# Attention steps on the tensor engine: query broadcasts and key/value row transposes regrouped with the sample-maximum transpose and the attention product

A Trainium2 kernel in raw Bass, reviewed for correctness before it was run.

## The reference

~~~python
import jax, jax.numpy as jnp
from jax import lax
import numpy as np
D_MODEL = 2048
BATCH = 1
SEQ = 512
DEPTH = 1
DEC_BATCH = 8
DEC_SEQ = 1
PAST_LEN = 2048
PAGE_SIZE = 128
D_ATT = D_MODEL // 2
D_LRU = D_MODEL - D_ATT
HEAD_DIM = 128
N_ATT_HEADS = D_ATT // HEAD_DIM
N_LRU_BLOCKS = 8
LRU_BLOCK = D_LRU // N_LRU_BLOCKS
CONV_W = 4
LRU_C = 8.0
D_FF = 4 * D_MODEL
Q_BLOCK = 128
D_IN_COLS = 3 * D_ATT + N_ATT_HEADS + 2 * D_LRU
EPS = 1e-6
NEG_INF = -1e30
kernel_name = 'hymba_rglru_fox_decode_step'
def rms_norm(x, g):
    xf = x.astype(jnp.float32)
    y = xf * lax.rsqrt(jnp.mean(xf * xf, axis=-1, keepdims=True) + EPS)
    return (y * g.astype(jnp.float32)).astype(x.dtype)
def causal_conv(x, buf, w, b):
    T = x.shape[1]
    xp = jnp.concatenate([buf.astype(x.dtype), x], axis=1)
    out = b
    for j in range(CONV_W):
        out = out + w[j] * xp[:, j:j + T]
    return out.astype(x.dtype), xp[:, T:]
def rg_lru(x, h0, wa, ba, wx, bx, lam):
    B, T, _ = x.shape
    xb = x.reshape(B, T, N_LRU_BLOCKS, LRU_BLOCK)
    r = jax.nn.sigmoid((jnp.einsum('btnc,ncd->btnd', xb, wa).reshape(B, T, D_LRU) + ba).astype(jnp.float32))
    i = jax.nn.sigmoid((jnp.einsum('btnc,ncd->btnd', xb, wx).reshape(B, T, D_LRU) + bx).astype(jnp.float32))
    log_a = -LRU_C * r * jax.nn.softplus(-lam.astype(jnp.float32))
    a = jnp.exp(log_a)
    b_in = jnp.sqrt(-jnp.expm1(2.0 * log_a)) * i * x.astype(jnp.float32)
    def step(h, ab):
        a_t, b_t = ab
        h = a_t * h + b_t
        return h, h
    h_T, hs = lax.scan(step, h0.astype(jnp.float32), (a.swapaxes(0, 1), b_in.swapaxes(0, 1)))
    return hs.swapaxes(0, 1).astype(x.dtype), h_T.astype(x.dtype)
def fox_block(q_blk, q_pos, Fq, k_all, v_all, Fk, k_pos):
    s = jnp.einsum('bqhd,bkhd->bhqk', q_blk.astype(jnp.float32), k_all.astype(jnp.float32)) * (HEAD_DIM ** -0.5)
    s = s + (Fq.transpose(0, 2, 1)[:, :, :, None] - Fk.transpose(0, 2, 1)[:, :, None, :])
    mask = k_pos[None, :] <= q_pos[:, None]
    s = jnp.where(mask[None, None], s, NEG_INF)
    p = jax.nn.softmax(s, axis=-1)
    return jnp.einsum('bhqk,bkhd->bqhd', p, v_all.astype(jnp.float32))
def forgetting_attention(q, k_all, v_all, logf_all, n_past):
    B, Tq = q.shape[0], q.shape[1]
    Tk = k_all.shape[1]
    F = jnp.cumsum(logf_all.astype(jnp.float32), axis=1)
    Fq = F[:, n_past:]
    k_pos = jnp.arange(Tk)
    q_pos = n_past + jnp.arange(Tq)
    qb = Q_BLOCK if Tq % Q_BLOCK == 0 else Tq
    nb = Tq // qb
    qs = q.reshape(B, nb, qb, N_ATT_HEADS, HEAD_DIM).swapaxes(0, 1)
    Fqs = Fq.reshape(B, nb, qb, N_ATT_HEADS).swapaxes(0, 1)
    qps = q_pos.reshape(nb, qb)
    out = lax.map(lambda a: fox_block(a[0], a[2], a[1], k_all, v_all, F, k_pos), (qs, Fqs, qps))
    return out.swapaxes(0, 1).reshape(B, Tq, D_ATT).astype(q.dtype)
def hybrid_layer(x, past_k, past_v, past_logf, conv_buf, h0,
                 g_mix, w_in, b_f, w_conv, b_conv, w_gate_a, b_gate_a, w_gate_x, b_gate_x,
                 lru_lambda, g_att_out, g_lru_out, w_out, g_ffn, w_up, w_down):
    B, T, _ = x.shape
    xn = rms_norm(x, g_mix)
    z = jnp.einsum('btd,dc->btc', xn, w_in)
    cuts = [D_ATT, 2 * D_ATT, 3 * D_ATT, 3 * D_ATT + N_ATT_HEADS, 3 * D_ATT + N_ATT_HEADS + D_LRU]
    q, k, v, f_logit, xl, gl = jnp.split(z, cuts, axis=-1)
    q = q.reshape(B, T, N_ATT_HEADS, HEAD_DIM)
    k = k.reshape(B, T, N_ATT_HEADS, HEAD_DIM)
    v = v.reshape(B, T, N_ATT_HEADS, HEAD_DIM)
    logf = jax.nn.log_sigmoid((f_logit + b_f).astype(jnp.float32)).astype(x.dtype)
    if past_k is None:
        n_past = 0
        k_all, v_all, logf_all = k, v, logf
    else:
        n_past = past_k.shape[1]
        k_all = jnp.concatenate([past_k.astype(k.dtype), k], axis=1)
        v_all = jnp.concatenate([past_v.astype(v.dtype), v], axis=1)
        logf_all = jnp.concatenate([past_logf.astype(logf.dtype), logf], axis=1)
    att = forgetting_attention(q, k_all, v_all, logf_all, n_past)
    xc, new_buf = causal_conv(xl, conv_buf, w_conv, b_conv)
    hs, h_T = rg_lru(xc, h0, w_gate_a, b_gate_a, w_gate_x, b_gate_x, lru_lambda)
    lru = jax.nn.gelu(gl) * hs
    mix = jnp.concatenate([rms_norm(att, g_att_out), rms_norm(lru, g_lru_out)], axis=-1)
    x = x + jnp.einsum('btc,cd->btd', mix, w_out)
    hf = jnp.einsum('btd,df->btf', rms_norm(x, g_ffn), w_up)
    x = x + jnp.einsum('btf,fd->btd', jnp.square(jax.nn.relu(hf)), w_down)
    return x, k, v, logf, new_buf, h_T
def setup_inputs(seed: int = 0) -> dict:
    key = jax.random.key(seed)
    ks = jax.random.split(key, 32)
    n_pages = PAST_LEN // PAGE_SIZE
    n_used = DEC_BATCH * n_pages
    n_pool = (n_used * 5) // 4
    f32 = jnp.float32
    def nrm(k, shape, scale):
        return jax.random.normal(k, shape, f32) * scale
    x_prompt = nrm(ks[0], (BATCH, SEQ, D_MODEL), 1.0)
    x_sample = nrm(ks[1], (DEC_BATCH, DEC_SEQ, D_MODEL), 1.0)
    cache_k = nrm(ks[2], (DEPTH, n_pool, PAGE_SIZE, N_ATT_HEADS, HEAD_DIM), 1.0)
    cache_v = nrm(ks[3], (DEPTH, n_pool, PAGE_SIZE, N_ATT_HEADS, HEAD_DIM), 1.0)
    cache_logf = jax.nn.log_sigmoid(3.0 + nrm(ks[4], (DEPTH, n_pool, PAGE_SIZE, N_ATT_HEADS), 0.5))
    state_conv = nrm(ks[5], (DEPTH, DEC_BATCH, CONV_W - 1, D_LRU), 1.0)
    state_h = nrm(ks[6], (DEPTH, DEC_BATCH, D_LRU), 0.5)
    page_table = jax.random.permutation(ks[7], n_pool)[:n_used].reshape(DEC_BATCH, n_pages).astype(jnp.int32)
    g_mix = 1.0 + nrm(ks[8], (DEPTH, D_MODEL), 0.02)
    w_in = nrm(ks[9], (DEPTH, D_MODEL, D_IN_COLS), D_MODEL ** -0.5)
    b_f = 3.0 + nrm(ks[10], (DEPTH, N_ATT_HEADS), 0.3)
    w_conv = nrm(ks[11], (DEPTH, CONV_W, D_LRU), CONV_W ** -0.5)
    b_conv = nrm(ks[12], (DEPTH, D_LRU), 0.02)
    w_gate_a = nrm(ks[13], (DEPTH, N_LRU_BLOCKS, LRU_BLOCK, LRU_BLOCK), LRU_BLOCK ** -0.5)
    b_gate_a = nrm(ks[14], (DEPTH, D_LRU), 0.02)
    w_gate_x = nrm(ks[15], (DEPTH, N_LRU_BLOCKS, LRU_BLOCK, LRU_BLOCK), LRU_BLOCK ** -0.5)
    b_gate_x = nrm(ks[16], (DEPTH, D_LRU), 0.02)
    a_c = jax.random.uniform(ks[17], (DEPTH, D_LRU), f32, 0.9, 0.999)
    s = a_c ** (1.0 / LRU_C)
    lru_lambda = jnp.log(s) - jnp.log1p(-s)
    g_att_out = 1.0 + nrm(ks[18], (DEPTH, D_ATT), 0.02)
    g_lru_out = 1.0 + nrm(ks[19], (DEPTH, D_LRU), 0.02)
    w_out = nrm(ks[20], (DEPTH, D_ATT + D_LRU, D_MODEL), (D_ATT + D_LRU) ** -0.5)
    g_ffn = 1.0 + nrm(ks[21], (DEPTH, D_MODEL), 0.02)
    w_up = nrm(ks[22], (DEPTH, D_MODEL, D_FF), D_MODEL ** -0.5)
    w_down = nrm(ks[23], (DEPTH, D_FF, D_MODEL), D_FF ** -0.5)
    g_final = 1.0 + nrm(ks[24], (D_MODEL,), 0.02)
    return {'x_prompt': x_prompt, 'x_sample': x_sample, 'cache_k': cache_k, 'cache_v': cache_v,
            'cache_logf': cache_logf, 'state_conv': state_conv, 'state_h': state_h,
            'page_table': page_table, 'g_mix': g_mix, 'w_in': w_in, 'b_f': b_f,
            'w_conv': w_conv, 'b_conv': b_conv, 'w_gate_a': w_gate_a, 'b_gate_a': b_gate_a,
            'w_gate_x': w_gate_x, 'b_gate_x': b_gate_x, 'lru_lambda': lru_lambda,
            'g_att_out': g_att_out, 'g_lru_out': g_lru_out, 'w_out': w_out, 'g_ffn': g_ffn,
            'w_up': w_up, 'w_down': w_down, 'g_final': g_final}
def reference(x_prompt, x_sample, cache_k, cache_v, cache_logf, state_conv, state_h, page_table,
              g_mix, w_in, b_f, w_conv, b_conv, w_gate_a, b_gate_a, w_gate_x, b_gate_x,
              lru_lambda, g_att_out, g_lru_out, w_out, g_ffn, w_up, w_down, g_final):
    n_pages = page_table.shape[1]
    past_len = n_pages * cache_k.shape[2]
    xp, xs = x_prompt, x_sample
    pk, pv, pf, pc, ph = [], [], [], [], []
    sk, sv, sf, sc, sh = [], [], [], [], []
    for l in range(DEPTH):
        w = (g_mix[l], w_in[l], b_f[l], w_conv[l], b_conv[l], w_gate_a[l], b_gate_a[l],
             w_gate_x[l], b_gate_x[l], lru_lambda[l], g_att_out[l], g_lru_out[l], w_out[l],
             g_ffn[l], w_up[l], w_down[l])
        zero_buf = jnp.zeros((xp.shape[0], CONV_W - 1, D_LRU), xp.dtype)
        zero_h = jnp.zeros((xp.shape[0], D_LRU), xp.dtype)
        xp, k1, v1, f1, c1, h1 = hybrid_layer(xp, None, None, None, zero_buf, zero_h, *w)
        dec_b = xs.shape[0]
        past_k = cache_k[l][page_table].reshape(dec_b, past_len, N_ATT_HEADS, HEAD_DIM)
        past_v = cache_v[l][page_table].reshape(dec_b, past_len, N_ATT_HEADS, HEAD_DIM)
        past_f = cache_logf[l][page_table].reshape(dec_b, past_len, N_ATT_HEADS)
        xs, k2, v2, f2, c2, h2 = hybrid_layer(xs, past_k, past_v, past_f, state_conv[l], state_h[l], *w)
        pk.append(k1); pv.append(v1); pf.append(f1); pc.append(c1); ph.append(h1)
        sk.append(k2); sv.append(v2); sf.append(f2); sc.append(c2); sh.append(h2)
    y_prompt = rms_norm(xp, g_final)
    y_sample = rms_norm(xs, g_final)
    return (y_prompt, y_sample,
            jnp.stack(pk), jnp.stack(pv), jnp.stack(pf), jnp.stack(pc), jnp.stack(ph),
            jnp.stack(sk), jnp.stack(sv), jnp.stack(sf), jnp.stack(sc), jnp.stack(sh))
_drawn_inputs = setup_inputs
def setup_inputs(seed=0):
    import zlib
    import numpy as np
    out = dict(_drawn_inputs(seed))
    spreads = {}
    factors = {'b_gate_a': 8.0,
     'b_gate_x': 7.28,
     'g_att_out': 5.419,
     'g_lru_out': 5.305,
     'g_ffn': 3.652,
     'g_final': 2.783}
    for name, (base, spread) in spreads.items():
        noise = np.random.default_rng([zlib.crc32(name.encode()), seed]).standard_normal(out[name].shape)
        drawn = base * np.exp(spread * noise) if base else spread * noise
        out[name] = __import__('jax').numpy.asarray(drawn.astype(out[name].dtype))
    for name, factor in factors.items():
        out[name] = (out[name] * factor).astype(out[name].dtype)
    return out
~~~

## The kernel before

This version passed the check below.

Parts that the change does not touch are left out, as marked.

~~~python
from contextlib import ExitStack
import concourse.bass as bass
from concourse import mybir
F32 = mybir.dt.float32
F32R = mybir.dt.float32r
I32 = mybir.dt.int32
U32 = mybir.dt.uint32
ALU = mybir.AluOpType
ACT = mybir.ActivationFunctionType
AX = mybir.AxisListType
P = 128
EPS = 1e-6
NEG = -1e30
LRU_C = 8.0
def hymba_step(nc, x_prompt, x_sample, cache_k, cache_v, cache_logf, state_conv, state_h, page_table,
               g_mix, w_in, b_f, w_conv, b_conv, w_gate_a, b_gate_a, w_gate_x, b_gate_x, lru_lambda,
               g_att_out, g_lru_out, w_out, g_ffn, w_up, w_down, g_final,
               y_prompt, y_sample, new_k_p, new_v_p, new_f_p, new_conv_p, new_h_p,
               new_k_s, new_v_s, new_f_s, new_conv_s, new_h_s):
    SEQ, D = x_prompt.shape[1], x_prompt.shape[2]
    NB = x_sample.shape[0]
    T = SEQ + NB
    HT = T // 2
    HB = SEQ - HT
    KD = D // P
    NH, HD = cache_k.shape[3], cache_k.shape[4]
    DA = NH * HD
    NL = (D - DA) // P
    NPG = page_table.shape[1]
    FF = w_up.shape[2]
    CW = w_conv.shape[1]
    TT = SEQ // P
    SCALE = float(HD) ** -0.5
    CH = 8
    CF = 4
    NC = FF // P // CF
    NKS, NVS = 4, 4
    NHH = NH // 2
    VQ = P // NHH
# ... lines 40 to 46 left out
    COL_F, COL_X, COL_G = 3 * DA, 3 * DA + NH, 3 * DA + NH + NL * P
    U_Q, U_L = 0, NH
    U_O = U_L + 4 * NH
    U_F = U_O + KD
    U_A = U_O + CH
    T_F = U_O + 2 * KD
    KB = KD // 2
    PROD = 7
    UPS, DOWNS = PROD * CF // 2, KD // 2
    OPS = UPS + DOWNS
    SLOT = tuple(i % 3 for i in range(UPS)) + (2, 0, 1, 2, 1, 0, 1, 2)
    NB_RAW = 6
    BLOCKS = ((2, 1, 0, 3), (0, 4, 5, 2))
    DOWN_BLOCK = (3, 1, 2, 0, 2, 1, 0, 3)
    LOADS = tuple(b[r] for b in BLOCKS for r in (0, 2, 1, 3, 0)) + DOWN_BLOCK
    PER_CHUNK = [LOADS.count(b) for b in range(NB_RAW)]
    PER_DOWN = [DOWN_BLOCK.count(b) for b in range(NB_RAW)]
    R_CONV, R_BCONV = 0, CW * NL
    R_BA, R_BX, R_LAM = R_BCONV + NL, R_BCONV + 2 * NL, R_BCONV + 3 * NL
    R_GATT, R_GLRU = R_LAM + NL, R_LAM + 2 * NL
    R_GMIX = R_GLRU + NL
    R_GFFN, R_GFIN = R_GMIX + KD, R_GMIX + 2 * KD
    assert R_GFIN + KD == P
    xT_spill = nc.dram_tensor("xT_spill", [P, KD, T], F32, kind="Internal").ap()
    with ExitStack() as ctx:
        def sb(name, shape, dt=F32, scope=ctx):
            return scope.enter_context(nc.sbuf_tensor(name, shape, dt))
        def sem(name):
            return ctx.enter_context(nc.semaphore(name))
        PS = ctx.enter_context(nc.psum_tensor("PS", [P, 8, 512], F32))
        row_scope = ExitStack()
        sb("A_heads", [P, KD - 2, T], scope=row_scope)
        QROW = sb("QROW", [P, T], F32R, row_scope)
        FROW = sb("FROW", [P, T], F32R, row_scope)
        row_scope.close()
        A = sb("A", [P, KD, T])
        RAW = sb("RAW", [P, 2, 2048])
# ... lines 84 to 88 left out
        TMP = [TMP0, TMP1]
        tmp_scope.close()
        WH = [sb(f"WH{s}", [P, 2048], F32R) for s in (1, 0)][::-1]
        WL = [sb(f"WL{s}", [P, 2048], F32R) for s in (1, 0)][::-1]
# ... lines 93 to 95 left out
        PRM = sb("PRM", [P, P])
        first_scope, mix_scope, ffn_scope, x_scope = ExitStack(), ExitStack(), ExitStack(), ExitStack()
        XH = sb("XH", [P, KD, T], F32R, x_scope)
        XLF = sb("XLF", [P, KD, T], scope=tmp_scope)
        tmp_scope.close()
        XL = sb("XL", [P, KD, T], F32R, x_scope)
        loop_scope = ExitStack()
        PGT = sb("PGT", [1, NB * NPG], I32, loop_scope)
        SUF = sb("SUF", [P, NH, NB, NPG], scope=loop_scope)
        maskneg = sb("maskneg", [P, P], F32R, loop_scope)
        SEL = sb("SEL", [P, 2, NH], scope=loop_scope)
        SELQ = sb("SELQ", [P, 2], F32R, loop_scope)
        SELF = sb("SELF", [P, 1], F32R, loop_scope)
        FT = sb("FT", [P, TT, NH], scope=loop_scope)
        LS = sb("LS", [P, TT + 2, NH], scope=loop_scope)
        CPOS = sb("CPOS", [P, NL], scope=loop_scope)
        CNEG = sb("CNEG", [P, NL], scope=loop_scope)
        H0 = sb("H0", [P, NL, NB], scope=loop_scope)
        CST = sb("CST", [P, NL, NB * (CW - 1)], scope=loop_scope)
        XT = sb("XT", [P, TT, D], scope=first_scope)
        XS = sb("XS", [NB, D], scope=first_scope)
        PRW = sb("PRW", [P, P], scope=first_scope)
        first_scope.close()
        sb("rows_setup", [P, 6240], scope=first_scope)
        XN = sb("XN", [P, KD, T], scope=first_scope)
        RS0 = sb("RS0", [P, T], scope=first_scope)
        DG = sb("DG", [P, TT, P], scope=first_scope)
        DGS = sb("DGS", [NB, NB], scope=first_scope)
        MS0 = sb("MS0", [P, TT + 1], scope=first_scope)
        RK0 = sb("RK0", [P, TT + 1], scope=first_scope)
        FW = sb("FW", [P, KD, NH], scope=first_scope)
        FG = sb("FG", [P, KD, NH], scope=first_scope)
        BF = sb("BF", [P, 1], scope=first_scope)
        first_scope.close()
        LG = sb("LG", [P, P, NH], scope=first_scope)
        LT = sb("LT", [P, NH, P], scope=first_scope)
        MT = sb("MT", [P, NH, P], scope=first_scope)
        SHW = sb("SHW", [NB, NL * P], scope=first_scope)
        SCW = sb("SCW", [NB * (CW - 1), NL * P], scope=first_scope)
        YH = sb("YH", [P, T], scope=first_scope)
        FOLD = sb("FOLD", [P, NH], scope=first_scope)
        IDX = sb("IDX", [P, 1], U32, first_scope)
        TOT = sb("TOT", [P, NH], scope=first_scope)
# ... lines 139 to 141 left out
        YF = sb("YF", [P, TT + 2, NH], scope=first_scope)
        Z0, Z1, Z2 = (sb(f"Z{n}", [P, TT + 2, NH], scope=first_scope) for n in range(3))
        first_scope.close()
        KR = sb("KR", [P, NKS, NH * HD], scope=mix_scope)
        VR = sb("VR", [P, NVS, NH * HD], scope=mix_scope)
        PP = sb("PP", [P, NH, NPG], scope=mix_scope)
        VOS = sb("VOS", [P, 2, HD], scope=mix_scope)
        DEN = sb("DEN", [P, NH, NB], scope=mix_scope)
        PVS = sb("PVS", [P, NH, NB], scope=mix_scope)
        QB = sb("QB", [P, NH * HD], scope=mix_scope)
        GW = sb("GW", [P, 2, P], scope=mix_scope)
# ... lines 153 to 156 left out
        PR = sb("PR", [P, 1280], scope=mix_scope)
        vT = PR[:, 0:SEQ]
        FLAST = sb("FLAST", [P, SEQ], F32R, tmp_scope)
        tmp_scope.close()
        PT = sb("PT", [P, 1280], scope=mix_scope)
        XC = sb("XC", [P, T], scope=mix_scope)
        XW = sb("XW", [P, CW - 1 + SEQ + NB * CW], scope=mix_scope)
        SC = sb("SC", [P, NH, NPG], scope=mix_scope)
        SHF = sb("SHF", [P, NH, NPG], scope=mix_scope)
        KS = sb("KS", [P, NH, NB], scope=mix_scope)
        VS = sb("VS", [P, NH, NB], scope=mix_scope)
        MX = sb("MX", [P, NH, NB], scope=mix_scope)
        M8 = sb("M8", [P, NH], scope=mix_scope)
        MR = sb("MR", [NH, 1], scope=mix_scope)
        MD = sb("MD", [NH, NH], scope=mix_scope)
        NM = sb("NM", [P, TT], scope=mix_scope)
        NMS = sb("NMS", [P, TT], scope=mix_scope)
        SUMS = sb("SUMS", [P, TT], scope=mix_scope)
        RSUM = sb("RSUM", [P, TT], scope=mix_scope)
        HALL = sb("HALL", [P, 1 + NB, NL], scope=mix_scope)
        CVALL = sb("CVALL", [P, (1 + NB) * (CW - 1), NL], scope=mix_scope)
# ... lines 178 to 180 left out
        SSL, SSA, RSL, RSA, NMEAN, TA, TB = (kr[:, n * T:(n + 1) * T] for n in range(7))
        NSQ = [XW[:, 0:T], XC[:, 0:T]]
        NXR = 3
        XR = [vr[:, 2 * NH * HD + n * T:2 * NH * HD + (n + 1) * T] for n in range(NXR)]
        QS, MG, MQ = (QB[:, 512 + 64 * n:576 + 64 * n].rearrange("p (h b) -> p h b", h=NH) for n in range(3))
        KROW, VROW = VR[0:NB, 0, :], VR[0:NB, 1, :]
        TXF = sb("TXF", [P, 6, KB * HT], scope=ffn_scope)
        HHF = sb("HHF", [P, CF, T], scope=ffn_scope)
        HF = sb("HF", [P, CF, T], scope=ffn_scope)
        ffn_scope.close()
        TX = sb("TX", [P, 6, KB * HT], F32R, ffn_scope)
        HH = sb("HH", [P, CF, T], F32R, ffn_scope)
        HL = sb("HL", [P, CF, T], F32R, ffn_scope)
        RS = sb("RS", [P, T], scope=ffn_scope)
        MS = sb("MS", [P, TT + 1], scope=ffn_scope)
        RK = sb("RK", [P, TT + 1], scope=ffn_scope)
        ffn_scope.close()
        TH = [TX[:, 2 * n, :].rearrange("p (k t) -> p k t", k=KB) for n in range(3)]
        TL = [TX[:, 2 * n + 1, :].rearrange("p (k t) -> p k t", k=KB) for n in range(3)]
        TF = [TXF[:, 2 * n + 1, :].rearrange("p (k t) -> p k t", k=KB) for n in range(3)]
        B12 = TXF[:, 4, :].rearrange("p (k t) -> p k t", k=KB)
        tx = TXF[:, :, :].rearrange("p n f -> p (n f)")
        SQ, GA = (tx[:, n * T:(n + 2) * T].rearrange("p (s t) -> p s t", s=2) for n in (0, 3))
        ACC = tx[:, 2 * T:3 * T]
        hf = HF[:, :, :]
        RING_H, RING_L = ([W[0][:, 1024:2048], W[1][:, 0:1024], W[0][:, 0:1024]] for W in (WH, WL))
        RB = [RAW[:, 1 - b // 2, 1024 * (b % 2):1024 * (b % 2 + 1)] for b in range(4)] + [t[:, :] for t in TMP]
        x_scope.close()
        YT = sb("YT", [P, TT, D])
        YS = sb("YS", [NB, D])
# ... lines 211 to 274 left out
        OUT_ORDER = [out_tile(u, m) for u in range(NH) for m in range(2)]
# ... lines 276 to 319 left out
        U_SCALED = U_Q + 4
        QUARTER_0, QUARTER_1 = slice(0, 512), slice(512, 1024)
        FIRST_HALF, SECOND_HALF = slice(0, 1024), slice(1024, 2048)
        half = [slice(0, HT), slice(HT, T)]
        E0 = KD - 4
        TOKENS = [slice(0, 2 * P), slice(2 * P, T)]
# ... lines 326 to 331 left out
        QUARTERS = ((0, 0), (1, 1), (0, 1), (1, 0))
# ... lines 333 to 338 left out
        S_AT = [(4, 0), (4, 128), (5, 0), (6, 0)]
        P_AT = [0, 128, 384, 768]
        PT_BANK = [(4, 0), (5, 0), (6, 0), (6, 256)]
        PT_AT = [0, 512, 896, 1152]
        VALUES_AT = {(1, 21): 0, (2, 21): 4, (3, 21): 8}
        OLDER_AT = {(0, 21): 12}
        MT_PS, MAX_PS = PS[0:NH, 6, P:2 * P], PS[:, 6, 2 * P:2 * P + NH]
        MT_LAST, MAX_LAST = PS[0:NH, 4, 3 * P:4 * P], PS[:, 5, 3 * P:3 * P + NH]
        GATE_ROWS = PS[:, :, :].rearrange("p b n -> p (b n)")[:, 5 * 512 - HT:5 * 512 - HT + 2 * T]
        GATE_PARTS = ((0, slice(0, HT)), (0, slice(HT, T)), (1, slice(0, 512 - HT)), (1, slice(512 - HT, T)))
        VO = PS[:, 7, 0:2 * HD]
        VO_COLS = PS[:, 7, 2 * HD:2 * HD + NH]
# ... lines 351 to 354 left out
        def _(sp):
# ... lines 356 to 366 left out
            def cols(view, c):
                return view[:, :, bass.ds(c, P)]
            rows = [(w_conv[0], R_CONV), (b_conv, R_BCONV), (b_gate_a, R_BA), (b_gate_x, R_BX), (lru_lambda, R_LAM),
                    (g_att_out, R_GATT), (g_lru_out, R_GLRU), (g_mix, R_GMIX), (g_ffn, R_GFFN),
                    (g_final.rearrange("(a n) -> a n", a=1), R_GFIN)]
            sp.dma_start(XS[:, :], x_sample[:, 0, :]).then_inc(xs_in, 16)
            for j in range(TT):
                sp.dma_start(XT[:, j, :], x_prompt[0, j * P:(j + 1) * P, :]).then_inc(x_in[j], 16)
                for src, r in rows[4 * j:4 * j + 4]:
                    n = src.shape[0] * src.shape[1] // P
                    sp.dma_start(PRW[r:r + n, :], src.rearrange("a (n q) -> (a n) q", q=P)).then_inc(table_in, 16)
# ... lines 378 to 412 left out
            def out_cols(u):
                rows = slice(NH, KD) if u < CH else slice(0, NH)
                c = P * out_tile(u % CH, 0)
                return w_out_v[:, rows, c:c + 2 * P]
            def step(i, head, prev, nxt, older=True):
                def values(h, pages):
                    for b in pages:
                        value_page(h, b, not older)
                ahead = 4 if head else 2
                for q in range(4):
                    if q == 0 and prev and older:
                        values(i - 2, range(12, 12 + ahead))
                    if q and prev:
                        values(i - 1, range(4 * q - 4, 4 * q - 4 + ahead))
                    if head:
                        src = [lambda: cols(w_in_v, COL_X + P * i), lambda: cols(w_in_v, COL_G + P * i),
                               lambda: cols(w_in_v, DA + P * (i + 1)) if nxt else out_cols(0),
                               lambda: cols(w_in_v, 2 * DA + P * (i + 1)) if nxt else out_cols(1)][q]()
                        load_unit(U_L + 2 + q, 2 * i, src)
                    else:
                        load_unit(U_O + 2 + q, 0, out_cols(2 + q))
                    if head and q == 1:
                        if prev:
                            sp.wait_ge(gates_ps, i)
# ... lines 437 to 440 left out
                    if q and prev:
                        values(i - 1, range(4 * q - 4 + ahead, 4 * q))
                if not head:
                    load_unit(U_O + 6, 0, out_cols(6))
                    values(i - 1, range(12, NPG))
# ... lines 446 to 499 left out
            def up_block(c, j, r, after):
                ks, m = ((slice(0, KB), 0), (slice(0, KB), 1), (slice(KB, KD), 1), (slice(KB, KD), 0), (slice(KB, KD), 1))[r]
                block(c, 5 * j + r, lambda: w_up_v[:, ks, bass.ds(P * (CF * c + 2 * j + m), P)], after)
            def up_blocks(c):
                up_block(c, 0, 0, lo_of(c - 1, UPS + 4))
# ... lines 505 to 513 left out
            def down_blocks(c):
# ... lines 515 to 519 left out
                for d in range(DOWNS):
                    block(c, 10 + d, lambda: w_down_v[one(c), :, :, 2 * P * d:2 * P * (d + 1)].rearrange("a p k c -> p (a k) c"), after[d])
            down_blocks(0)
            with sp.Fori(1, NC) as c:
# ... lines 524 to 642 left out
        def _(act):
# ... lines 644 to 815 left out
            def rows_out(full, dst, samples, i):
                nc.scalar.activation(dst[:, 0:HT], PS[:, 2 * full, 0:HT], ACT.Copy)
                nc.scalar.activation(dst[:, HT:SEQ], PS[:, 2 * full + 1, 0:HB], ACT.Copy)
                nc.scalar.activation(samples[:, one(i), :].rearrange("p a b -> p (a b)"), PS[:, 2 * full + 1, HB:HT], ACT.Copy)\
                    .then_inc(tile_out[full], 1)
            def step(i, head, prev, older=True, final=False):
                def broadcast_query():
                    if head:
                        act.wait_ge(qb_ps, i + 1)
                        if prev:
# ... lines 826 to 828 left out
                def next_hi():
                    if head:
                        split_hi(U_L + 1, 2 * i)
                if prev:
                    gates(i - 1, next_hi, broadcast_query)
                else:
                    next_hi()
                    broadcast_query()
                if head:
                    slot = tile_wait(U_L, 2 * i)
                    split_hi(U_L + 2, 2 * i)
                if prev and older:
                    values_out(i - 2)
                if prev:
                    probabilities(i - 1)
                if head:
                    if prev:
                        act.wait_ge(s_done, i)
# ... lines 847 to 856 left out
                if prev:
                    transposed(i - 1)
                if head:
                    rows_out(tile_wait(U_L + 1, 2 * i), vT, VS, i)
                    split_hi(U_L + 3, 2 * i)
                if prev:
                    attended(i - 1)
                if head:
                    slot = tile_wait(U_L + 2, 2 * i)
                    if prev:
# ... lines 867 to 896 left out
            def out_hi(u):
                split_hi(U_O + u, 0, U_O + max(2 * (u - 1), 0))
            gates(NH - 1, lambda: None, lambda: out_hi(1))
            act.wait_ge(lru_done, NL)
            head_hi(KD - 1)
# ... lines 902 to 1111 left out
        def _(dve):
            V = nc.vector
# ... lines 1114 to 1278 left out
            def recurrence(h, meanwhile, final=False, last=False):
                R, I, TH, U = PR[:, 0:T], PR[:, T:2 * T], PT[:, 0:T], XW[:, CW - 1:CW - 1 + T]
# ... lines 1281 to 1308 left out
            def conv(i):
# ... lines 1310 to 1323 left out
                V.tensor_copy(CVALL[:, CW - 1:, one(i)].rearrange("p (b j) a -> p b (j a)", b=NB), tails[:, :, 1:CW])\
                    .then_inc(conv_done, 1)
            def maximum(h, rows=MT_PS):
                dve.wait_ge(mt_ps, h + 1)
                V.tensor_reduce(MR[:, :], rows, AX.X, ALU.max)
                dve.drain()
                V.tensor_scalar(MD[:, :], ident[0:NH, 0:NH], MR[:, 0:1], None, ALU.mult).then_inc(md_ready, 1)
            def shift(h, top, first=False):
# ... lines 1332 to 1334 left out
                V.tensor_tensor(SHF[:, :, :], SC[:, :, :], top.unsqueeze(2).to_broadcast([P, NH, NPG]), ALU.subtract)\
                    .then_inc(shifted, 1)
            def step(i, head, prev, first=False, final=False):
                h = i - 1
                if head:
                    if not prev:
                        split_lo(U_L + 1, 0)
# ... lines 1342 to 1344 left out
                if prev:
# ... lines 1346 to 1351 left out
                    next_query(h)
                if head:
                    dve.wait_ge(qb_ready, i + 1)
                    score(i, range(0, 2))
                if head:
                    score(i, range(2, 4))
                    split_lo(U_L + 2, 2 * i)
                if prev:
                    row_maxima(h)
                elif head:
                    dve.wait_ge(cum_ready, 8)
                    r = 3 * VQ
                    V.tensor_tensor(QROW[r:r + NH, 0:SEQ], PS[r:r + NH, 6, :], QROW[r:r + NH, 0:SEQ].bitcast(F32),
                                    ALU.subtract).then_inc(cum_ready, 1)
                if head:
                    score(i, range(4, 6))
                if prev:
                    denominators(h)
                if prev:
                    normalized(h)
                if head:
                    score(i, range(6, 8))
                if head:
                    if prev:
                        score(i, range(8, 10))
                    split_lo(U_L + 3, 2 * i)
                    if not prev:
                        score(i, range(8, 10))
                if head:
                    score(i, range(10, 12))
                if head:
                    if prev:
                        score(i, range(12, 14))
# ... lines 1385 to 1389 left out
                    if not prev:
                        score(i, range(12, 14))
                if head and not final:
                    last_scores(i)
            def last_scores(i):
# ... lines 1395 to 1610 left out
            def add_rows(c, d, m, pair=None):
                pair = (2 if d % 2 == 0 else 0) + m if pair is None else pair
                dve.wait_ge(down_done, KD * c + 2 * d + m + 1)
                rows = A[:, 2 * d + m, :].rearrange("p (a t) -> p a t", a=2)
                V.tensor_tensor(rows, rows, pair_view(pair), ALU.add).then_inc(d_out[pair // 2], 1)
            def down(c, first=False):
                if not first:
# ... lines 1618 to 1774 left out
        def _(pe):
# ... lines 1776 to 1793 left out
            def unit(n, half, tile, tile_half, insert={}, kts=range(KD), first=True, last=True, ready=None, halves=False, used=None):
# ... lines 1795 to 1799 left out
                if first:
                    if not halves:
                        pe.wait_ge(lo_done, 2 * w + slot + 1)
                    if not (isinstance(tw, int) and tw == 0):
                        pe.wait_ge(tile_out[pair], tw)
                ins = products(XH, XL, lambda k: WH[slot][:, k * P:(k + 1) * P], lambda k: WL[slot][:, k * P:(k + 1) * P],
                               [PS[:, 2 * pair + c, 0:HT] for c in range(2)], kts, insert, first, last, ready, used)
                if last:
# ... lines 1808 to 1811 left out
            def out_products(u, m, kts, insert={}, ready=None):
# ... lines 1813 to 1817 left out
                last = kts[-1] == k0 + NH - 1
                ins = products(XH, XL, lambda k: WH[slot][:, (2 * (k - k0) + m) * P:(2 * (k - k0) + m + 1) * P],
                               lambda k: WL[slot][:, (2 * (k - k0) + m) * P:(2 * (k - k0) + m + 1) * P],
                               [PS[:, 2 * pair + c, 0:HT] for c in range(2)], kts, insert, kts[0] == k0, last, ready)
                if last:
# ... lines 1823 to 1829 left out
            def first_pair(lag, insert):
                for t in range(KD + lag):
                    for slot, k in ((0, t), (1, t - lag)):
# ... lines 1833 to 1837 left out
                        if k == KD // 2:
                            pe.wait_ge(lo_done, slot + 1)
                        ins = products(XH, XL, lambda k: WH[slot][:, k * P:(k + 1) * P], lambda k: WL[slot][:, k * P:(k + 1) * P],
                                       [PS[:, 2 * slot + c, 0:HT] for c in range(2)], [k], first=k == 0, last=k == KD - 1)
                        if k == KD - 1:
# ... lines 1843 to 1972 left out
                    mm(dst, qcur[:, t * P:(t + 1) * P], kT[:, 0:n], start=True, stop=False)
                    mm(dst, SELF[:, 0:1].to_broadcast([P, P]), (FLAST if last else FROW)[:, 0:n], start=False, stop=False)
                    ins = mm(dst[:, n - P:n], ident_r[:, :], maskneg[:, :], start=False, stop=True)
                ins.then_inc(s_done, 1)
            def transpose_probs(h):
                pe.wait_ge(p_norm, h + 1)
                for j in range(TT):
                    bank, c = PT_BANK[j]
                    for t in range(j, TT):
                        ins = tr(PS[:, bank, c + (t - j) * P:c + (t - j + 1) * P],
                                 PR[:, P_AT[t] + j * P:P_AT[t] + (j + 1) * P], ident[:, :])
                    if j != 2:
                        ins.then_inc(pt_ps, 1)
            def attend(h):
                pe.wait_ge(vtok_ready, h + 1)
                for j in range(TT):
                    pe.wait_ge(pt_ready, 3 * h + min(j + 1, 3))
                    ins = mm(PS[:, 4, j * P:SEQ], vtok[:, j, :], PT[:, PT_AT[j]:PT_AT[j] + (TT - j) * P],
                             start=j == 0, stop=j == TT - 1)
                ins.then_inc(att_ps, 1)
            def last_states():
                hr = (CW - 1) * NL * (NB + 1) // 2
                cv = CVALL[:, :, :].rearrange("p r n -> p (r n)")
                pe.wait_ge(lru_done, NL)
                pe.wait_ge(pt_ready, 3 * NH)
                tr(PS[0:NL * (NB + 1), 5, 0:P], HALL[:, :, :].rearrange("p r n -> p (r n)"), ident[:, :])
                for g in range(2):
                    ins = tr(PS[0:hr, 5, (g + 1) * P:(g + 2) * P], cv[:, g * hr:(g + 1) * hr], ident[:, :])
                ins.then_inc(tail_h, 1)
            def merge_sums():
                pe.wait_ge(merge_in, 1)
                pe.wait_ge(att_ready, NH)
                new_s = PS[:, 4, 0:NH * NB]
                mm(new_s, ones[:, :], qcur[:, 0:64], start=True, stop=False)
                mm(new_s, ones[0:NB, :], qcur[0:NB, 64:128], start=False, stop=True)
                mm(PS[:, 6, 0:NH * NB], ones[:, :], DEN[:, :, :].rearrange("p h b -> p (h b)"), start=True, stop=True)\
                    .then_inc(merge_ps, 1)
            def lru_sums():
                pe.wait_ge(merge_in, 2)
                pe.wait_ge(tail_rows, 1)
                pe.wait_ge(nsq_used, NH + 1)
                norm_sums(SSL, 4)
            def att_sums():
                pe.wait_ge(nsq_used, 2 * NH + 1)
                pe.wait_ge(sample_ss, 1)
                pe.wait_ge(pvs_ready, NB)
                norm_sums(SSA, 6)
            def sample_rows():
                pe.wait_ge(ms_read, 2)
                for src, b0 in ((KS, 4), (VS, 6)):
                    for h in range(NH):
                        ins = tr(PS[0:NB, b0 + h // 4, (h % 4) * P:(h % 4 + 1) * P], src[:, h, :], ident[:, :])
                ins.then_inc(tail_t, 1)
            def max_rows(i, dst=MT_PS):
                pe.wait_ge(m8_ready, i)
                tr(dst, M8[:, :], ident[:, :]).then_inc(mt_ps, 1)
            def max_all(i, dst=MAX_PS):
                pe.wait_ge(md_ready, i)
                mm(dst, ones[0:NH, :], MD[:, :], start=True, stop=True).then_inc(max_ps, 1)
            def step(i, head, prev, older=True, final=False):
                def queries():
                    if not prev:
                        slot, w = at(U_L - 1, 0)
                        pe.wait_ge(tile_out[slot], w + 1)
                        pe.wait_ge(cum_ready, 6)
                        for n in range(NH):
                            ins = mm(PS[:, 4 + n // 4, n % 4 * P:(n % 4 + 1) * P], A[:, n, SEQ:SEQ + 1].to_broadcast([P, P]), ident[:, :],
                                     start=True, stop=True)
                        ins.then_inc(qb_ps, 1)
                        return
                    if isinstance(i, int) and i == 1:
                        pe.wait_ge(cum_ready, 9)
                    pe.wait_ge(qcol_ready, i)
                    pe.wait_ge(sig_done, i)
                    for n in range(2):
                        ins = mm(PS[:, 4 + n, :], SELQ[:, n:n + 1].to_broadcast([P, P]), QROW[:, 0:SEQ], start=True, stop=True)
                    ins.then_inc(qb_ps, 1)
                def head_scores():
                    if head:
                        pe.wait_ge(qb_ready, i + 1)
                    pe.wait_ge(shifted, i)
                    scores(i - 1)
                    if older:
                        value_cols(i - 2)
                def rows():
                    pe.wait_ge(tile_out[at(U_L, 0)[0]], at(U_L, 2 * i)[1] + 1)
                    if prev:
                        pe.wait_ge(pt_ready, 3 * i)
                    for j in range(TT):
                        ins = tr(PS[:, 5, j * P:(j + 1) * P], kT[:, j * P:(j + 1) * P], ident[:, :])
                    ins.then_inc(ktr_ps, 1)
                    pe.wait_ge(tile_out[at(U_L + 1, 0)[0]], at(U_L + 1, 2 * i)[1] + 1)
                    for j in range(TT):
                        ins = tr(PS[:, 6, j * P:(j + 1) * P], vT[:, j * P:(j + 1) * P], ident[:, :])
                    ins.then_inc(vtr_ps, 1)
                extra = {}
                if head:
                    if not prev:
                        extra[1, 5] = other_rows
                    extra[0, 13 if prev else 5] = queries
                    extra[3, 7] = rows
                if prev:
                    extra[0, 15] = lambda: max_rows(i)
                    extra[0, 21] = lambda: max_all(i)
                    extra[1, 5] = head_scores
                    extra[2, 15] = lambda: transpose_probs(i - 1)
                    extra[2, 27] = lambda: attend(i - 1)
                def places(q, n):
                    f = []
                    if prev and (q, n) in VALUES_AT:
                        f.append(lambda: values(i - 1, VALUES_AT[q, n], NVS))
                    if prev and older and (q, n) in OLDER_AT:
                        f.append(lambda: values(i - 2, OLDER_AT[q, n], NVS))
                    if (q, n) in extra:
                        f.append(extra[q, n])
                    return f
                for q in range(4):
                    insert = {n: places(q, n) for n in range(2 * KD)}
                    if final and q == 3:
                        unit(U_L + q, 2 * i, U_L + q, 2 * i, insert, kts=range(NH, KD), last=False).then_inc(xn_passed, 1)
                        for f in insert[KD - 1]:
                            f()
                        unit(U_L + q, 2 * i, U_L + q, 2 * i, {n - KD: f for n, f in insert.items() if n >= KD},
                             kts=range(0, NH), first=False)
                    else:
                        unit(U_L + q, 2 * i, U_L + q, 2 * i, insert)
                if head:
                    pe.wait_ge(gw_full, 32 * (i + 1))
                    pe.wait_ge(conv_done, i + 1)
                    if prev:
                        pe.wait_ge(att_ready, i)
                    pe.wait_ge(ktok_ready, i + 1)
                    pe.wait_ge(vtok_ready, i + 1)
                    for g, sl in GATE_PARTS:
                        ins = mm(GATE_ROWS[:, g * T + sl.start:g * T + sl.stop], GW[:, g, :], XC[:, sl], start=True, stop=True,
                                 skip_group_check=True)
                    ins.then_inc(gates_ps, 1)
            pe.wait_ge(cum_ready, 3)
            step(0, True, False)
            step(1, True, True, False)
            with pe.Fori(2, NH - 1) as i:
                step(i, True, True)
            step(NH - 1, True, True, final=True)
            h, last_b = NH - 1, NB - 1
            slot, w = at(U_O, 0)
            pe.wait_ge(lo_done, 2 * w + slot + 1)
            for k in range(NH, KD):
                for m in range(2):
                    out_products(0, m, [k], ready={0: (xl_ready, 2 * KD + k - NH + 1)})
                if k == NH + 4:
                    values(last_b - 1, 12, 2)
                if k == KD - 2:
                    values(last_b - 1, 14, 2)
            def head_scores():
                pe.wait_ge(shifted, NB)
                scores(h, last=True)
                value_cols(last_b - 1)
            out_unit(1, {14: [lambda: max_rows(NB, MT_LAST)], 20: [lambda: max_all(NB, MAX_LAST)], 24: [head_scores]})
            out_unit(2, {7: [lambda: values(last_b, 0, NVS)], 9: [lambda: transpose_probs(h)], 19: [lambda: attend(h)]})
            out_unit(3, {9: [lambda: values(last_b, 4, NVS)]})
            out_unit(4, {3: [lambda: values(last_b, 8, NVS)], 13: [last_states], 25: [merge_sums], 29: [lambda: values(last_b, 12, NVS)]})
            out_unit(5, {9: [lambda: value_cols(last_b)], 17: [lru_sums]})
            out_unit(6, {7: [att_sums]})
            out_unit(7, {13: [sample_rows]})
            pe.wait_ge(xl_ready, 3 * KD)
            pe.wait_ge(sample_lo, 1)
            for u in range(CH, 2 * CH):
                out_unit(u)
            def residual_sums():
                pe.wait_ge(acc_used, KD + 2)
                pe.wait_ge(ms_read, 2)
                for c in range(2):
                    ins = mm(PS[:, 4 + c, 0:HT], ones[:, :], ACC[:, c * HT:(c + 1) * HT], start=True, stop=True)
                ins.then_inc(ss_done, 1)
            for n in range(CF):
                if n == 0:
                    unit(U_F, 0, T_F, 0, {21: [residual_sums]}, kts=OUT_ORDER, ready={a: (xl_ready, 3 * KD + a + 1) for a in range(KD)})
                else:
                    unit(U_F + n, 0, T_F + n, 0)
            FIRST, SECOND = slice(0, HT), slice(HT, T)
            OPERAND = ((XH[:, 0:KB, FIRST], XL[:, 0:KB, FIRST]), (TH[0], TL[0]), (TH[1], TL[1]),
                       (XH[:, KB:KD, FIRST], XL[:, KB:KD, FIRST]), (XH[:, 0:KB, SECOND], XL[:, 0:KB, SECOND]),
                       (XH[:, KB:KD, SECOND], XL[:, KB:KD, SECOND]), (TH[2], TL[2]))
            BANK = (0, 1, 2, 0, 2, 1, 2)
            def up_pair(c, j):
                n = pair_count(c, j)
                for q in range(PROD):
                    i = PROD * j + q
                    xh, xl = OPERAND[q]
                    wh, wl = RING_H[SLOT[i]], RING_L[SLOT[i]]
                    pe.wait_ge(f_lo, op_count(c, i) + 1)
                    if isinstance(c, int) and c == 1 and j == 0 and q == 0:
                        pe.wait_ge(t_lo, 7)
                    if q == 0:
                        if j == 0:
                            pe.wait_ge(d_out[0], out_count(c, 0, 0))
                        else:
                            pe.wait_ge(scaled_done, scaled_count(n - 1, 0))
                    if j == 0 and q == 2:
                        pe.wait_ge(d_out[0], out_count(c, 0, 1))
                    if j and q == 1:
                        pe.wait_ge(combined_done, after_12(n - 1))
# ... lines 2175 to 2190 left out
                    ins.then_inc(up_done, 1)
            def down_tile(c, d, m, pair, kts, rows={}):
                i = UPS + d
                wh, wl = RING_H[SLOT[i]], RING_L[SLOT[i]]
                return products(HH, HL, lambda k: wh[:, (2 * k + m) * P:(2 * k + m + 1) * P], lambda k: wl[:, (2 * k + m) * P:(2 * k + m + 1) * P],
                                [PS[:, 2 * pair + c2, 0:HT] for c2 in range(2)], kts, insert=rows, first=kts[0] == 0, last=kts[-1] == CF - 1)
            def hidden_wait(c, k):
                if isinstance(c, int) and c == 0:
# ... lines 2199 to 2266 left out
            for t in range(2, E0):
# ... lines 2268 to 2271 left out
                down_tile(c, t // 2, t % 2, t % 2, range(CF),
                          {2: [lambda: y_rows((t - 2) // 4, (t - 2) % 4)]}).then_inc(down_done, 1)
            def token_sums(src, tiles, dst, first):
                for t in tiles:
# ... lines 2276 to 2298 left out
            def split_products(e, insert):
# ... lines 2300 to 2311 left out
                ins.then_inc(down_done, 1)
            split_products(0, {1: [lambda: y_rows(E0 // 4 - 1, 2)]})
            split_products(1, {1: [lambda: y_rows(E0 // 4 - 1, 3)]})
            for e in range(2, 8):
                split_products(e, {1: [lambda: y_split(e - 2)], 0: [half_sums] if e == 5 else []})
            pe.wait_ge(ms_read, 4)
            y_split(6)
# ... lines 2319 to 2324 left out
_INS = ['x_prompt', 'x_sample', 'cache_k', 'cache_v', 'cache_logf', 'state_conv', 'state_h', 'page_table',
        'g_mix', 'w_in', 'b_f', 'w_conv', 'b_conv', 'w_gate_a', 'b_gate_a', 'w_gate_x', 'b_gate_x', 'lru_lambda',
        'g_att_out', 'g_lru_out', 'w_out', 'g_ffn', 'w_up', 'w_down', 'g_final']
def kernel(**inputs):
# ... lines 2329 to 2332 left out
    B, S, D = a['x_prompt'].shape
    NB, S1 = a['x_sample'].shape[:2]
    L, _, _, H, HD = a['cache_k'].shape
# ... lines 2336 to 2340 left out
    args = [nc.dram_tensor(f"in_{n}", a[n].shape, mybir.dt.from_np(a[n].dtype), kind="ExternalInput").ap() for n in _INS]
    args += [nc.dram_tensor(f"out_{i}", s, F32, kind="ExternalOutput").ap() for i, s in enumerate(outs)]
# ... lines 2343 to 2346 left out
~~~

## The change

In the steps that carry a previous head, the tensor engine's small jobs run at fewer insertion points between the projection products. The transpose of the sample maxima is issued at (0, 15), followed at once by the broadcast of the next sample's query. The transposes of the new key and value rows follow the attention product at (2, 27) instead of waiting until (3, 7). The first step, which has no previous head, keeps its old places.

~~~diff
--- before.py
+++ after.py
@@ -2064,20 +2064,28 @@
                     pe.wait_ge(tile_out[at(U_L + 1, 0)[0]], at(U_L + 1, 2 * i)[1] + 1)
                     for j in range(TT):
                         ins = tr(PS[:, 6, j * P:(j + 1) * P], vT[:, j * P:(j + 1) * P], ident[:, :])
                     ins.then_inc(vtr_ps, 1)
+                def maximum_and_queries():
+                    max_rows(i)
+                    if head:
+                        queries()
+                def attend_and_rows():
+                    attend(i - 1)
+                    if head:
+                        rows()
                 extra = {}
                 if head:
                     if not prev:
                         extra[1, 5] = other_rows
-                    extra[0, 13 if prev else 5] = queries
-                    extra[3, 7] = rows
+                        extra[0, 5] = queries
+                        extra[3, 7] = rows
                 if prev:
-                    extra[0, 15] = lambda: max_rows(i)
+                    extra[0, 15] = maximum_and_queries
                     extra[0, 21] = lambda: max_all(i)
                     extra[1, 5] = head_scores
                     extra[2, 15] = lambda: transpose_probs(i - 1)
-                    extra[2, 27] = lambda: attend(i - 1)
+                    extra[2, 27] = attend_and_rows
                 def places(q, n):
                     f = []
                     if prev and (q, n) in VALUES_AT:
                         f.append(lambda: values(i - 1, VALUES_AT[q, n], NVS))
~~~

## The check

The check is the build for the chip, then a run in the instruction-level simulator with its race detector on. The run must end, and the outputs must be finite and agree with the reference within bounds. The ways it can end:

A. it passes
B. a data race: two accesses to the same memory (SBUF, PSUM or DRAM) that nothing orders, a PSUM bank conflict among them
C. a semaphore race: a wait that different increments can meet, or an increment or clear that is not ordered with a wait and can change what the wait sees
D. deadlock or hang: instructions wait on each other for ever, whether the build finds the cycle, the simulator stops, or the run times out
E. NaN or inf turns up in an output or on the way
F. wrong values: finite, but they differ from the reference by more than the check allows
G. a read of memory that was never written or still holds another tile's data, or an access out of bounds
H. the build refuses the kernel: no space, an operand or instruction that the hardware rules do not allow, or a check of the builder such as low-precision accumulation
I. the chip stops the program with an error

## The review, before the run

Two orders on the tensor engine change when `prev` holds. Before, `queries` (0, 13) preceded `max_rows` (0, 15); now `max_rows` comes first. `rows` moves from (3, 7) to just behind `attend` at (2, 27).

**`rows` after `attend`**
- `rows` writes banks 5 and 6, which held transposed probabilities (`PT_BANK`). It waits `pt_ready` for `3 * i`, and `attend(i - 1)` already waits for 3(i-1)+3 = 3i. Safe.
- `attend` accumulates in bank 4, which `rows` does not touch. The value products use bank 7.
- Deadlock: `rows` needs both `tile_out` counts for kT and vT. ScalarE writes vT after `transposed(i - 1)`, whose transposes PE issued at (2, 15), and before `attended(i - 1)`. Units 0 and 1 are complete by then. No visible step in that chain needs PE work behind (2, 27).
- vT aliases PR. PE's transposes of PR precede `pt_ps`, which `transposed` should wait for before vT is written. Unchanged.
- vtok cannot be replaced under `attend(i - 1)`, since `vtr_ps` still follows it in PE order.
- The gate products still wait `att_ready`, `ktok_ready` and `vtok_ready` before writing banks 4 to 6.

**First and final steps**
- With `prev` false, `queries` and `rows` keep (0, 5) and (3, 7).
- In the final step the split of q = 3 loses only `rows`; nothing is dropped.
- At i = 1, `cum_ready` 9 is now waited for after `max_rows(1)`. It covers a VectorE read of bank 6. That read stands before `last_scores(0)` in VectorE's step, so `m8_ready` should cover it.

**`max_rows` ahead of `queries`: the least trusted place**

`MT_PS = PS[0:NH, 6, P:2 * P]` is bank 6, columns 128 to 255, partitions 0 to 7.

`GATE_ROWS` starts at 5·512 − 260 = 2300 and has length 1040, so it ends at 3340. That is bank 4 from column 252, all of bank 5, and bank 6 columns 0 to 267. The last of `GATE_PARTS` fills bank 6 on all 128 partitions, so `MT_PS` lies inside the second gate's rows.

PE writes these gates at the end of step i−1 and increments `gates_ps`. ScalarE reads them in `gates(i - 1, ...)` at the start of its step i. The signal that they are read is `sig_done`, and PE waits for it inside `queries`: `pe.wait_ge(sig_done, i)`.

In the old order that wait also stood before `max_rows`. Now the transpose is issued behind `pe.wait_ge(m8_ready, i)` alone.

Does `m8_ready` imply `sig_done`? It counts the page-score maxima of sample i−1. Those appear to be finished by VectorE in `last_scores(i - 1)`, at the end of its step i−1. The recurrence that consumes the gates comes later, in step i. The body of `last_scores` is not shown, but nothing visible makes it wait for the sigmoids.

Does the unit itself imply it? `unit(U_L, 2 * i)` waits `lo_done` for weights that appear to be split in the preceding step. Its `tile_out` wait concerns an earlier tile of pair 0. ScalarE splits the next weights, U_L+1, only inside `gates`, and they matter only at q = 1. No other insertion precedes n = 15.

So from i = 1 a PE write into bank 6 and a ScalarE read of the same bytes are unordered. The elapsed half unit makes the read likely to be over, but that is not an ordering. The Trainium skill's PSUM page also says that a TensorE write and a ScalarE read in one bank and quadrant collide even at disjoint columns.

The last sample's `MT_LAST` also overlaps gate rows, in bank 4. There `out_unit(1)` needs weights split by `out_hi(1)`, which `gates(NH - 1, ...)` calls at the place of the query broadcast, necessarily after `sig_done`. The in-loop position has no such cover.

**Other points**
- Semaphore totals are unchanged; each increment still occurs once per step.
- Arithmetic, shapes and dtypes are unchanged.
- - No deadlock from the swap: of the tensor engine's work, `m8_ready` needs only what is issued in earlier steps, the previous query's broadcast among it.

Chances: A 0.16, B 0.73, C 0.02, D 0.05, E 0.01, F 0.01, G 0.01, H 0.01, I 0.00.

Forecast: B

## The result

The version failed with a data race.

~~~text
PsumBankConflict: PSUM bank conflict (core 0): PE WRITE(PS) and the earlier Activation READ(PS) both use PSUM bank 6, partitions 0-31, and nothing orders them: the earlier instruction is Activation instruction #95 and engine PE is only synchronized with Activation instructions through #91. Two engines may not access one 2048-byte PSUM bank within the same 32-partition quadrant at the same time, reads included and whether or not their bytes overlap (here partitions 0-127 on Activation and 0-7 on PE): the bank is one single-ported RAM per partition and the hardware does not arbitrate. On trn2 the NEFF runs to completion and NRT reports TRAINIUM_NC_ERROR_TYPE_PSUM_COLLISION (NRT_EXEC_COMPLETED_WITH_ERR, code 1004), a colliding read can return corrupted data and a colliding Activation or DVE write is mostly dropped; measured for every pairing of a PE write, an Activation read or write and a DVE read or write in one block, clean across quadrants and across banks. Order the two with a semaphore wait, or put them on different banks. (neuron-cc's scheduler fences such pairs, in a pass concourse does not run; Tile serializes the accesses to each PSUM bank.)
Prior Instruction I-2821 : ACT Activation out=[dt.float32@PR_set+520:[[1280, 128], [1, 520]]] in=[dt.float32@PS_set+2820:[[4096, 128], [1, 520]], dt.float32@PRM_set+48:[[128, 128], [1, 1]], 1, 0] func=ActivationFunctionType.Sigmoid  update:S[sig_done]++1
Current Instruction I-7404 :  PE Matmult wait:S[m8_ready]>=1 out=[dt.float32@PS_set+3200:[[4096, 8], [1, 128]]] in=[dt.float32@ident_r_set:[[128, 128], [1, 128]], dt.float32@M8_set:[[8, 128], [1, 8]]] start_tensor_calc=True stop_tensor_calc=True is_transpose=True tile_size=(128, 32) tile_position=(0, 0)  update:S[mt_ps]++1
~~~

## The repair

A later version passed the same check. Against the failing version:

~~~diff
--- before.py
+++ after.py
@@ -2059,34 +2059,34 @@
                     if prev:
                         pe.wait_ge(pt_ready, 3 * i)
                     for j in range(TT):
                         ins = tr(PS[:, 5, j * P:(j + 1) * P], kT[:, j * P:(j + 1) * P], ident[:, :])
                     ins.then_inc(ktr_ps, 1)
                     pe.wait_ge(tile_out[at(U_L + 1, 0)[0]], at(U_L + 1, 2 * i)[1] + 1)
                     for j in range(TT):
                         ins = tr(PS[:, 6, j * P:(j + 1) * P], vT[:, j * P:(j + 1) * P], ident[:, :])
                     ins.then_inc(vtr_ps, 1)
-                def maximum_and_queries():
-                    max_rows(i)
+                def queries_and_maximum():
                     if head:
                         queries()
+                    max_rows(i)
                 def attend_and_rows():
                     attend(i - 1)
                     if head:
                         rows()
                 extra = {}
                 if head:
                     if not prev:
                         extra[1, 5] = other_rows
                         extra[0, 5] = queries
                         extra[3, 7] = rows
                 if prev:
-                    extra[0, 15] = maximum_and_queries
+                    extra[0, 15] = queries_and_maximum
                     extra[0, 21] = lambda: max_all(i)
                     extra[1, 5] = head_scores
                     extra[2, 15] = lambda: transpose_probs(i - 1)
                     extra[2, 27] = attend_and_rows
                 def places(q, n):
                     f = []
                     if prev and (q, n) in VALUES_AT:
                         f.append(lambda: values(i - 1, VALUES_AT[q, n], NVS))
                     if prev and older and (q, n) in OLDER_AT:
~~~

## Why

**The fault.** Two lines make it: `extra[0, 15] = maximum_and_queries`, and the body of that function, which calls `max_rows(i)` before `queries()`. Before the change, `queries` stood at (0, 13) and `max_rows` at (0, 15). In a step with a previous head, `queries` contains `pe.wait_ge(sig_done, i)`. That wait also held back `max_rows`, which itself waits for nothing but `m8_ready`.

**The addresses.**
- With T = 520 and HT = 260, `GATE_ROWS` starts at 5·512 − 260 = 2300.
- The second gate starts at 2300 + 520 = 2820 and ends at 3339. Bank 6 starts at 3072, so this gate holds bank 6, columns 0 to 267, on all 128 partitions.
- `MT_PS = PS[0:NH, 6, P:2 * P]` starts at 6·512 + 128 = 3200 and covers 128 columns on partitions 0 to 7. It lies inside the second gate's rows.

The message prints the same numbers. The Activation instruction is a Sigmoid that reads 520 columns from `PS_set+2820`. The PE instruction is a transpose of `M8` that writes 128 columns at `PS_set+3200`.

**The trip.** The transpose waits for `m8_ready>=1`, and `max_rows(i)` waits for `m8_ready` to reach `i`, so this is `step(1, True, True, False)`. The Sigmoid takes its bias from `PRM` column 48, which is `R_BX` for head 0 (32 + 16). It writes `PR_set+520`, which is `PR[:, T:2 * T]`, and increments `sig_done`.

**The order of events.**
- At the end of `step(0, True, False)`, PE writes head 0's gate rows and increments `gates_ps`.
- In step 1, ScalarE reads them through sigmoids, and the one in the message announces its end by `sig_done`.
- PE reaches (0, 15) and issues the transpose behind `m8_ready` alone. Only afterwards does it enter `queries()` and wait for `sig_done`.

The checker finds PE synchronized with Activation through #91, while the Sigmoid is #95. So neither `m8_ready` nor any earlier wait on PE covers that read.

**The repair.** `queries_and_maximum` calls `queries()` and then `max_rows(i)`. `pe.wait_ge(sig_done, i)` again precedes the transpose in PE's program order. The Sigmoid in the message carries the `sig_done` increment itself, so the wait is met only when the read is complete. This is a cure, because it restores a real dependency.

Moving the query broadcast from (0, 13) to (0, 15) is kept in the passing version and did no harm. `attend_and_rows` at (2, 27) is also unchanged by the repair, so the move of `rows` has nothing to do with the failure. Renaming the function and its entry in `extra` only carries the swap.

**Not settled.** The run stopped at the first conflict, so steps 2 to 7 of the failing version were not run. The same code and banks recur there. Which wait brought PE as far as Activation #91 cannot be read from the message.

## On a chip

Yes, it could do harm: the Trainium skill's PSUM page says that a TensorE write and a ScalarE read in one bank and quadrant at once raise a collision error, the run ending with status 1004, and that the reader can get wrong data. By the code's addresses, a transpose that landed before the sigmoid's read would also overwrite gate rows on partitions 0 to 7. How often the two would overlap in time on a chip was not run.

## The review in hindsight

The review forecast B and named the cause. The deciding step was to work out the extent of `GATE_ROWS` and find `MT_PS` inside it in bank 6. It then asked which wait tells PE that ScalarE has read those rows: "In the old order that wait also stood before `max_rows`."

It went on to test the substitutes, namely `m8_ready`, the `lo_done` and `tile_out` waits of `unit`, and other insertions before n = 15. In the code shown, it found none that reaches the sigmoids. The message agrees, with PE synchronized through Activation #91 against a read at #95. It placed the race from i = 1 on, and the run failed at i = 1.

It cleared the move of `rows` behind `attend` on the waits it could see. The repaired version keeps that move and passes. No real flaw shows. Its account of where `m8_ready` is produced rested on a body not shown, and the review said so.

## What to carry to other kernels

When two pieces of work on one engine change places, list every wait inside the piece that used to come first. Any of them may have protected the second piece, whose own waits need not name the buffer it overwrites. For PSUM, turn each view into banks and 32-partition quadrants, since two engines' accesses to disjoint columns of one bank and quadrant still conflict: a scratch region that shares them with a wide view, such as gate rows that cross banks, needs each new write ordered behind the completion of another engine's read of that view, directly or through other waits. A semaphore that says an operand is ready does not by itself say that the destination bank is free.
